# A change to a kernel

A Trainium2 kernel in raw Bass. Each change is traced through the code before it is run; then its result is given, and at the end why.

## The inputs

From the reference program:

~~~python
D_MODEL = 1024
BATCH = 1
SEQ = 256
DEPTH = 1
DEC_BATCH = 8
DEC_SEQ = 8
PAST_LEN = 2048
PAGE_SIZE = 128
MIX_WIDTH = D_MODEL
ATTN_WIDTH = MIX_WIDTH // 2
CONV_CH = MIX_WIDTH - ATTN_WIDTH
N_HEADS = 8
HEAD_DIM = ATTN_WIDTH // N_HEADS
MOBA_BLOCK = 256
MOBA_TOPK = 3
Q_CHUNK = 32
CONV_K = 31
GN_GROUPS = 8
D_FF = ((8 * D_MODEL // 3 + 255) // 256) * 256
DEEPNORM_ALPHA = (2.0 * DEPTH) ** 0.25
DEEPNORM_BETA = (8.0 * DEPTH) ** -0.25
LN_EPS = 1e-5
NEG_INF = -1e30
kernel_name = 'hymba_moba_conformer_macaron_decoder_step'
_drawn_inputs = setup_inputs
def setup_inputs(seed: int = 0) -> dict:
    key = jax.random.key(seed)
    ks = jax.random.split(key, 32)
    n_pages = PAST_LEN // PAGE_SIZE
    n_pool = (DEC_BATCH * n_pages * 5) // 4
    f32 = jnp.float32
    def nrm(k, shape, s):
        return jax.random.normal(k, shape, f32) * s
    w_in = nrm(ks[8], (DEPTH, D_MODEL, 3 * ATTN_WIDTH + 2 * CONV_CH), D_MODEL ** -0.5)
    w_in = w_in.at[:, :, 2 * ATTN_WIDTH:3 * ATTN_WIDTH].multiply(DEEPNORM_BETA)
    page_table = jax.random.permutation(ks[5], n_pool)[:DEC_BATCH * n_pages].reshape(DEC_BATCH, n_pages).astype(jnp.int32)
    return {
        'x_prompt': nrm(ks[0], (BATCH, SEQ, D_MODEL), 1.0),
        'x_sample': nrm(ks[1], (DEC_BATCH, DEC_SEQ, D_MODEL), 1.0),
        'cache_k': nrm(ks[2], (DEPTH, n_pool, N_HEADS, PAGE_SIZE, HEAD_DIM), 1.0),
        'cache_v': nrm(ks[3], (DEPTH, n_pool, N_HEADS, PAGE_SIZE, HEAD_DIM), 1.0),
        'state_conv': nrm(ks[4], (DEPTH, DEC_BATCH, CONV_K - 1, CONV_CH), 1.0),
        'page_table': page_table,
        'c_prompt': nrm(ks[6], (BATCH, D_MODEL), 1.0),
        'c_sample': nrm(ks[7], (DEC_BATCH, D_MODEL), 1.0),
        'w_ada': nrm(ks[9], (DEPTH, D_MODEL, 9 * D_MODEL), D_MODEL ** -0.5),
        'b_ada': nrm(ks[10], (DEPTH, 9 * D_MODEL), 0.02),
        'ffn1_wg': nrm(ks[11], (DEPTH, D_MODEL, D_FF), D_MODEL ** -0.5),
        'ffn1_wu': nrm(ks[12], (DEPTH, D_MODEL, D_FF), D_MODEL ** -0.5),
        'ffn1_wd': nrm(ks[13], (DEPTH, D_FF, D_MODEL), D_FF ** -0.5 * DEEPNORM_BETA),
        'w_in': w_in,
        'w_dw': nrm(ks[14], (DEPTH, CONV_K, CONV_CH), CONV_K ** -0.5),
        'b_dw': nrm(ks[15], (DEPTH, CONV_CH), 0.02),
        'gn_g': 1.0 + nrm(ks[16], (DEPTH, CONV_CH), 0.05),
        'gn_b': nrm(ks[17], (DEPTH, CONV_CH), 0.02),
        'beta_attn': 1.0 + nrm(ks[18], (DEPTH, ATTN_WIDTH), 0.05),
        'beta_conv': 1.0 + nrm(ks[19], (DEPTH, CONV_CH), 0.05),
        'w_out': nrm(ks[20], (DEPTH, MIX_WIDTH, D_MODEL), MIX_WIDTH ** -0.5 * DEEPNORM_BETA),
        'ffn2_wg': nrm(ks[21], (DEPTH, D_MODEL, D_FF), D_MODEL ** -0.5),
        'ffn2_wu': nrm(ks[22], (DEPTH, D_MODEL, D_FF), D_MODEL ** -0.5),
        'ffn2_wd': nrm(ks[23], (DEPTH, D_FF, D_MODEL), D_FF ** -0.5 * DEEPNORM_BETA),
        'ln_g': 1.0 + nrm(ks[24], (DEPTH, 3, D_MODEL), 0.05),
        'ln_b': nrm(ks[25], (DEPTH, 3, D_MODEL), 0.02),
    }
def setup_inputs(seed=0):
    import zlib
    import numpy as np
    out = dict(_drawn_inputs(seed))
    spreads = {}
    factors = {'b_dw': 8.0, 'gn_g': 7.606, 'gn_b': 22.089, 'beta_attn': 64.0, 'beta_conv': 8.0}
    for name, (base, spread) in spreads.items():
        noise = np.random.default_rng([zlib.crc32(name.encode()), seed]).standard_normal(out[name].shape)
        drawn = base * np.exp(spread * noise) if base else spread * noise
        out[name] = __import__('jax').numpy.asarray(drawn.astype(out[name].dtype))
    for name, factor in factors.items():
        out[name] = (out[name] * factor).astype(out[name].dtype)
    return out
~~~

## The kernel

This version passes the check below. Parts that the changes do not touch are left out, as marked.

~~~python
from contextlib import ExitStack
import numpy as np
import concourse.bass as bass
from concourse import mybir
F32 = mybir.dt.float32
F32R = mybir.dt.float32r
I32 = mybir.dt.int32
U32 = mybir.dt.uint32
ALU = mybir.AluOpType
ACT = mybir.ActivationFunctionType
AX = mybir.AxisListType.X
AXY = mybir.AxisListType.XY
P = 128
D = 1024
NCH = D // P
# ... lines 16 to 35 left out
UC = 256
RING = 4
UMAX = NCH * UC
CB = ST + SEQ + DB * (ST + DT)
SB = ST + DT
QG = 32
# ... lines 42 to 52 left out
C_GOUT = C_GSUM + QG
C_EPSQ = C_GOUT + P
C_N = C_EPSQ + 1
def constants():
# ... lines 57 to 59 left out
    c[:, C_LN:C_LN + P] = 1.0 / D
# ... lines 61 to 64 left out
    for r in range(9):
        c[r::QG, C_SEL + r] = 1.0
# ... lines 67 to 81 left out
    for e in range(2):
        for r_ in range(2):
            at = C_TURN + QG * (2 * e + r_)
            c[:, at:at + QG] = ((h[:, None] == 2 * (col[None, :QG] // 8) + e) & (r[:, None] == r_) & (t[:, None] == col[None, :QG] % 8))
    c[:, C_GSUM:C_GSUM + 2] = (p[:, None] // 64 == np.arange(2)[None, :]) / 64.0
    c[:, C_GOUT:C_GOUT + P] = p[:, None] % QG == col[None, :] // 64
    return c
UP1, DN1, WIN, WOUT, UP2, DN2 = (0, 8, 22), (22, 30, 12), (34, 42, 10), (44, 50, 4), (48, 54, 22), (70, 76, 12)
ADA0 = 8
KVN, KV_RING = 64, 10
KV_LAST = (0, 1, 2, 3, 4, 5, 8, 9, 0, 1, 4, 5, 2, 3)
ACT_HIGH = (8 + 2, 8 + 5)
THIRD = 6
ADAN = 9 * D // UC
# ... lines 96 to 107 stand in the diff
STATE_AT = 4
TOKENS_AT = (6, 10, 12, 18)
QUERIES_AT = 17
# ... lines 111 to 141 left out
def slot_w(phase, u):
# ... lines 143 to 146 left out
    if phase[0] == UP2[0] and u < 2:
        return 1 + u
    return u % SLOTS
def slot_before(phase, u):
# ... lines 151 to 156 left out
    if phase[0] == UP2[0] and u < 4:
        return (WOUT[0] + 1, WOUT[0] + 2, WOUT[0] + 3, UP2[0])[u]
# ... lines 159 to 163 left out
def build(nc, i, o):
    es = ExitStack()
    with es:
        def sb(name, shape, dt=F32, stack=es):
            return stack.enter_context(nc.sbuf_tensor(name, shape, dt))
        def sem(name):
            return es.enter_context(nc.semaphore(name))
        bank = es.enter_context(nc.psum_tensor("bank", [P, 8, 512], F32))
# ... lines 172 to 180 left out
        adaT = sb("adaT", [P, 72, 9])
        raw = sb("raw", [P, RING, UMAX])
        with ExitStack() as scope:
            kT = sb("kT", [P, 2, UMAX], F32, scope)
            kvw = sb("kvw", [P, 2, UMAX], F32, scope)
            araw = sb("araw", [P, 2, UMAX], F32, scope)
# ... lines 187 to 190 left out
        par1 = sb("par1", [P, 120])
# ... lines 192 to 195 left out
        cT = sb("cT", [P, NCH, QG])
        pages = sb("pages", [1, DB * NPG], I32)
        tmp = sb("tmp", [P, 4, T])
        rows = sb("rows", [P, 2, UC])
# ... lines 200 to 210 left out
        with ExitStack() as scope:
# ... lines 212 to 216 left out
            qb = sb("qb", [P, DB, NH, QG], F32, scope)
            qo = sb("qo", [P, DB, NHP, QG], F32, scope)
# ... lines 219 to 245 left out
        grow, brow = raw[:, 0, 0:D], raw[:, 0, D:2 * D]
        grow_s, brow_s = raw[:, 1, 0:D // 2], raw[:, 1, D // 2:D]
        t_mean, t_sq, t_std, t_inv = (rows[:, 1, 4 * n:4 * n + 3] for n in range(4))
        gsam = rows[:, 0, :].rearrange("p (c k) -> p c k", c=NCC)
# ... lines 250 to 253 left out
        def landed(phase, u):
            return kvw[:, u, :] if phase is WOUT and u < 2 else raw[:, (phase[1] + u) % RING, :]
        def kv_raw(kvi):
# ... lines 257 to 259 left out
            return raw[:, k, :] if k < RING else (araw, kvw)[k // 2 - 2][:, k % 2, :]
# ... lines 261 to 267 left out
        ld_c, c_t, ld_ident = sem("ld_c"), sem("c_t"), sem("ld_ident")
        own_moved, gate_moved, third_prompt, third_sample = sem("own_moved"), sem("gate_moved"), sem("third_prompt"), sem("third_sample")
        ld_con, ld_par, ld_x, ld_pages, ld_state = sem("ld_con"), sem("ld_par"), sem("ld_x"), sem("ld_pages"), sem("ld_state")
        raw_in = [sem(f"raw_in{k}") for k in range(RING)]
        kv_in = [sem(f"kv_in{k}") for k in range(KV_RING)]
        w_hi, w_lo, w_used, ada_used = sem("w_hi"), sem("w_lo"), sem("w_used"), sem("ada_used")
# ... lines 274 to 280 stand in the diff
                             "xn_ready", "x_ready"))
        rest_ready, dsq_ready, vd_ready, yd_ready, nr_ready, spread_mm, xd_ready = (
            sem(n) for n in ("rest_ready", "dsq_ready", "vd_ready", "yd_ready", "nr_ready", "spread_mm", "xd_ready"))
        g_ready = [sem("g_ready1"), sem("g_ready2")]
        silu_ready = [sem("silu_ready1"), sem("silu_ready2")]
        u_ready = [sem("u_ready1"), sem("u_ready2")]
        h_ready = [sem("h_ready1"), sem("h_ready2")]
        hh_ready = [sem("hh_ready1"), sem("hh_ready2")]
        hl_ready = [sem("hl_ready1"), sem("hl_ready2")]
        n_ready = sem("n_ready")
        dve_step, act_step, pool_step = sem("dve_step"), sem("act_step"), sem("pool_step")
        win_mm, sig_ready, glu_ready, u_out = (sem(n) for n in ("win_mm", "sig_ready", "glu_ready", "u_out"))
        tok_t, tok_out, st_t, st_in, gl_t, gl_out = (sem(n) for n in ("tok_t", "tok_out", "st_t", "st_in", "gl_t", "gl_out"))
        pad_ready, conv_ready = sem("pad_ready"), sem("conv_ready")
        ps_mm, ps_ready, pmax_ready, pexp, pp_ready, pp_t, pp_out, pv_mm, pv_out = (
            sem(n) for n in ("ps_mm", "ps_ready", "pmax_ready", "pexp", "pp_ready", "pp_t", "pp_out", "pv_mm", "pv_out"))
        q_zero, q_ready = sem("q_zero"), sem("q_ready")
        gs_copy, gsum_ready, gate_mm, nmax_ready, swap_mm, rsum_mm, ri_ready = (
            sem(n) for n in ("gs_copy", "gsum_ready", "gate_mm", "nmax_ready", "swap_mm", "rsum_mm", "ri_ready"))
        kt_ready, kt_low, kt_high, k_used, s_evac, own_ready, eb_ready, ex_ready, pt_ready, pt_evac, v_used, av_evac = (
            sem(n) for n in ("kt_ready", "kt_low", "kt_high", "k_used", "s_evac", "own_ready", "eb_ready", "ex_ready",
                             "pt_ready", "pt_evac", "v_used", "av_evac"))
        acc_ready, acc_evac, at_mm = sem("acc_ready"), sem("acc_evac"), sem("at_mm")
        conv_prompt, conv_sample = sem("conv_prompt"), sem("conv_sample")
        gm_mm, gc_ready, gq_ready, gv_mm, gs_ready, gx_ready, gy_ready = (
            sem(n) for n in ("gm_mm", "gc_ready", "gq_ready", "gv_mm", "gs_ready", "gx_ready", "gy_ready"))
        gr_ready, ge_mm = sem("gr_ready"), sem("ge_mm")
        ld_rows, centred = sem("ld_rows"), sem("centred")
        ysum_step = sem("ysum_step")
        mf_ready = sem("mf_ready")
        fold_step, fold_ready = sem("fold_step"), sem("fold_ready")
        out_t, out_row, stored = sem("out_t"), sem("out_row"), sem("stored")
        stored_early, stored_conv = sem("stored_early"), sem("stored_conv")
        N_EARLY = 2 + DB + 1
        X_AT = 1
        def mod_chunks(u):
            return range(u - 2, u) if u and u % 2 == 0 else ()
# ... lines 318 to 329 stand in the diff
            _, page = nc.values_load_multi_w_load_instructions(
                pages[0:1, NPG * b:NPG * b + NPG], engines=[engine], min_val=0, max_val=NPOOL - 1,
                skip_runtime_bounds_check_because="a page table holds indices into the pool, as the reference reads it")
            return page
        def load_pages(eng, cache, kvi, page, xs=range(4)):
            slot = kv_raw(kvi)
            for x in xs:
                src = i["cache_" + cache][0][bass.ds(page[2 * x], 1)]
# ... lines 338 to 343 left out
        def _(sp):
# ... lines 345 to 347 left out
            def load(phase, u, src, size, wait):
                if wait is not None:
                    sp.wait_ge(*wait)
                k = slot_of(phase, u)
                sp.dma_start(raw[:, k, 0:size].rearrange("p (k c) -> p k c", c=UC), src).then_inc(raw_in[k], 16)
            def w_free(phase, u, u_=RING):
                if phase is UP2 and u_ < 2:
                    return (v_used, 24 + 7 + u)
# ... lines 356 to 365 stand in the diff
                sp.dma_start(raw[:, u % RING, :].rearrange("p (k c) -> p k c", c=UC),
                             cols(i["w_ada"], slice(UC * ADA_ORDER[u], UC * ADA_ORDER[u] + UC))).then_inc(raw_in[u % RING], 16)
                if u == 1:
                    sp.dma_start(xrow[:, 0:2, :], i["x_prompt"][0].rearrange("(t p) f -> p t f", p=P)).then_inc(ld_x, 16)
                    sp.dma_start(xrow[0:NS, 2, :], i["x_sample"].rearrange("b t f -> (b t) f")).then_inc(ld_x, 16)
            def down_weights(ffn, u):
                w = i[f"ffn{ffn + 1}_wd"][0].rearrange("(k p) c -> p k c", p=P)
                nb, third = down_unit(u)
# ... lines 374 to 393 stand in the diff
            down_weights(0, 3)
            for u in range(0, DN1[2], 2):
                if u:
                    load_ada(down_ada(u), down_ada(u))
                for n in DN_LEAD[u // 2]:
                    down_weights(0, n)
            sp.dma_start(pages[:, :], i["page_table"].rearrange("b n -> (b n)").unsqueeze(0)).then_inc(ld_pages, 16)
            sp.dma_start(o["conv_sample_new"][0, :, 0:ST - DT, :], i["state_conv"][0, :, DT:ST, :]).then_inc(stored, 16)
            for u, b in enumerate(WIN_ORDER):
                load(WIN, u, cols(i["w_in"], slice(UC * b, UC * b + UC)), NCH * UC, w_free(WIN, u))
                if u == RING - 1:
                    sp.wait_ge(w_used, DN1[0] + DN1[2])
# ... lines 406 to 425 left out
            def load_wout_rows(u):
                sp.wait_ge(kt_ready, 2 * (24 + 7 + u))
                sp.dma_start(kvw[:, u, :].rearrange("p (k c) -> p k c", c=2 * UC),
                             cols(i["w_out"], slice(0, 2 * UC))[:, WOUT_ROWS[u]:WOUT_ROWS[u] + 4, :]).then_inc(wo_in[u], 16)
            for kvi in range(KVN):
# ... lines 431 to 436 left out
                if before is not None:
                    cache_b, jb, kb = kv_chunk(before)
                    sp.wait_ge(*((kt_ready, 2 * (8 * jb + kb + 1)) if cache_b == "k" else (v_used, 8 * jb + kb + 1)))
                elif kvi < RING:
                    sp.wait_ge(w_lo, WIN[0] + WIN[2] - RING + kvi + 1)
                elif kvi < 9:
# ... lines 443 to 452 left out
                    store_conv()
                if kvi == KVN - RING - 1:
                    load_wout_rows(0)
# ... lines 456 to 462 stand in the diff
            sp.wait_ge(w_lo, DN2[0] + 9)
            for dst, name in ((grow, "ln_g"), (brow, "ln_b")):
                sp.dma_start(dst, i[name][0, 2].unsqueeze(0).to_broadcast([P, D])).then_inc(ld_rows, 16)
            sp.wait_ge(w_lo, DN2[0] + 10)
            for dst, name in ((grow_s, "ln_g"), (brow_s, "ln_b")):
                for h in range(2):
                    sp.dma_start(dst[64 * h:64 * h + 64, :], i[name][0, 2, 512 * h:512 * h + 512].unsqueeze(0).to_broadcast([NS, D // 2])).then_inc(ld_rows, 16)
            for n, (tt, half) in enumerate(OUT_GROUPS):
                sp.wait_ge(out_row, n + 1)
                if tt < 2:
                    c = slice(512 * half, 512 * half + 512)
# ... lines 474 to 482 left out
        def _(pool):
            def y_sums(n):
                for q in range(1, 2 if n == 1 else 4):
# ... lines 486 to 488 left out
                    pool.tensor_tensor(tmp[:, 3, :], yT[:, 0, :] if q == 1 else tmp[:, 3, :], yT[:, q, :], ALU.add).then_inc(ysum_step, 1)
            def late_sum(n):
                pool.wait_ge(y_ready, 8 * n + 6)
                pool.wait_ge(shift_ready, n + 1)
                pool.tensor_tensor(tmp[:, 3, :], yT[:, 4, :], yT[:, 5, :], ALU.add).then_inc(ysum_step, 1)
            def square_sum(n, q):
# ... lines 495 to 497 left out
                pool.tensor_tensor(tmp[:, 2, :], tmp[:, 0, :] if q == 1 else tmp[:, 2, :], tmp[:, q % 2, :], ALU.add).then_inc(sqsum_step, 1)
# ... lines 499 to 510 left out
            for n, name in enumerate(("b_dw", "gn_g", "gn_b", "beta_attn", "beta_conv")):
# ... lines 512 to 514 left out
            pool.wait_ge(ada_out, FOLD)
            sc = adaT[:, :, :].rearrange("p (s k n) r -> p s k n r", s=3, k=3)[:, 1:3, 1]
            sh = adaT[:, :, :].rearrange("p (s k n) r -> p s k n r", s=3, k=3)[:, 1:3, 0]
# ... lines 518 to 526 left out
            pool.tensor_scalar(par1[:, 96:112], par1[:, 96:112], ALPHA, None, ALU.mult).then_inc(fold_ready, 1)
            norm(0)
            pool.wait_ge(w_used, DN1[0] + DN1[2])
# ... lines 530 to 536 left out
            for c in range(1, NCC):
# ... lines 538 to 543 left out
                for k in range(THIRD if c == 3 else 0, TAPS):
# ... lines 545 to 550 left out
                    if k:
                        pool.wait_ge(pool_step, steps)
                        last = k == TAPS - 1
                        pool.tensor_tensor(acc_c, acc_c, to, ALU.add).then_inc(conv_ready if last else pool_step, 1)
# ... lines 555 to 559 left out
        def _(act):
            def hi(phase, u, size=NCH * UC, more=0):
                k = (phase[1] + u) % RING
                if phase is WOUT and u < 2:
# ... lines 564 to 569 left out
                if phase is WIN and u == 0:
                    act.wait_ge(ada_used, ADAN)
                if phase is WOUT and u < 2:
                    act.wait_ge(k_used, 32)
                if phase is WOUT and u == 2:
# ... lines 575 to 582 left out
            act.activation(cT[:, :, 0:9].rearrange("p k r -> p r k"), bank[:, 0, 384:456].rearrange("p (r k) -> p r k", r=9), ACT.Silu).then_inc(c_silu, 1)
            def ada_rows(a, a_, b=4):
                act.wait_ge(ada_used, a + 1)
                if a_ >= 2:
                    act.wait_ge(ada_t, a - 1)
                act.copy(rows[:, a_ % 2, :], bank[:, b + a_ % 2, 0:UC]).then_inc(ada_row, 1)
# ... lines 589 to 592 left out
            for u in range(ADA0):
                ada_rows(u, u)
# ... lines 595 to 601 left out
                split_m(u)
            hi(UP1, 0)
            split_m(ADA0)
# ... lines 605 to 611 stand in the diff
                            hi(phase, n, more=2 * (pair - pair_))
                        else:
                            hi_down(down, n - phase[2])
                    for cc in range(2):
                        if cc == 0:
                            act.wait_ge(gr, pair + 1)
                        else:
                            act.wait_ge(w_used, phase[0] + 2 * pair + 1)
                        if pair_:
                            act.wait_ge(hr, 2 * pair + cc - 1)
# ... lines 622 to 629 stand in the diff
                        act.copy(hh[:, bass.ds(2 * pair + cc, 1), :].rearrange("p a t -> p (a t)"), tmp[:, 2 + cc, :]).then_inc(hhr, 1)
# ... lines 631 to 638 stand in the diff
                    act.wait_ge(yc_ready, 2 * n + q // 2 + 1)
                else:
                    act.wait_ge(y_ready, 8 * n + q + 1)
                if q >= 2:
                    act.wait_ge(sqsum_step, 5 * n + max(q - 2, 1))
# ... lines 644 to 651 stand in the diff
                        hi(nxt, u + SLOTS - phase[2])
                    if u == 7:
                        for q in range(4):
# ... lines 655 to 658 left out
            def next_x(n, q):
                at = 8 * n + q
                act.activation(xT[:, q, :], yT[:, q, :], ACT.Identity, scale=par1[:, 72 + at:73 + at], bias=par1[:, 96 + at:97 + at]).then_inc(x_ready, 1)
            def norm(n, first, meanwhile=lambda: None):
                act.wait_ge(ld_con, 16)
                act.activation(warm[:, :], con[:, C_EPS:C_EPS + 1], ACT.Sqrt)
                for q in range(first, NCH):
# ... lines 666 to 695 left out
            up(0, UP1, DN1)
            down(DN1, WIN, 0)
# ... lines 698 to 883 left out
            hi(UP2, 0)
            for q in range(4):
                square(1, q)
            hi(UP2, 1)
            norm(1, 4, lambda: hi(UP2, 2))
            up(1, UP2, DN2)
# ... lines 890 to 897 left out
        def _(dve):
            step = [0]
            def link(ins):
                ins.then_inc(dve_step, 1)
                step[0] = step[0] + 1
                dve.wait_ge(dve_step, step[0])
            def lo(phase, u, size=NCH * UC, more=0):
# ... lines 905 to 909 left out
            dve.memset(cT[:, :, :], 0.0).then_inc(c_zero, 1)
            dve.wait_ge(par_t, 1)
            dve.tensor_copy(par1[:, :], bank[:, 1, 0:120]).then_inc(par_ready, 1)
# ... lines 913 to 915 left out
            one = par1[:, 0:72].rearrange("p (a b n) -> p a b n", a=3, b=3)[:, :, 1, :]
            link(dve.tensor_scalar(one, one, 1.0, None, ALU.add))
            def ada_turn(a, a_, b=6):
                dve.wait_ge(ada_t, a + 1)
# ... lines 920 to 925 stand in the diff
            def samples(ap):
                return ap[:, SEQ:T].rearrange("p (b t) -> p b t", b=DB)
            def vec(sub, kind, n):
                return adaT[:, (3 * sub + kind) * NCH + n, :]
            def per_seq(v):
                return v[:, 1:9].unsqueeze(2).to_broadcast([P, DB, DT])
            def modulate(sub, n):
                x, y = xT[:, n, :], yT[:, n, :]
                sc, sh = vec(sub, 1, n), vec(sub, 0, n)
                dve.tensor_scalar(y[:, 0:SEQ], x[:, 0:SEQ], sc[:, 0:1], sh[:, 0:1], ALU.mult, ALU.add)
                link(dve.tensor_tensor(samples(y), samples(x), per_seq(sc), ALU.mult))
                dve.tensor_tensor(samples(y), samples(y), per_seq(sh), ALU.add).then_inc(m_ready, 1)
# ... lines 938 to 940 left out
            def add_residual(sub, n, src, ready):
                dve.wait_ge(*ready)
                g = vec(sub, 2, n)
                dve.scalar_tensor_tensor(yT[:, n, 0:SEQ], src[:, 0:SEQ], g[:, 0:1], xT[:, n, 0:SEQ], ALU.mult, ALU.add)
                link(dve.tensor_tensor(samples(yT[:, n, :]), samples(src), per_seq(g), ALU.mult))
# ... lines 946 to 952 stand in the diff
                            lo(phase, n, more=2 * (pair - pair_))
                        else:
# ... lines 955 to 970 stand in the diff
                        f = bass.ds(2 * pair + cc, 1)
                        dve.tensor_tensor(hl[:, f, :].rearrange("p a t -> p (a t)"), tmp[:, 2 + cc, :],
                                          hh[:, f, :].rearrange("p a t -> p (a t)").bitcast(F32), ALU.subtract).then_inc(hlr, 1)
                up_pairs(dve, body)
            def shift(n):
                sums = bank[:, NORM_BANKS[n][0]:NORM_BANKS[n][0] + 1, 0:T].to_broadcast([P, 2, T])
                dve.wait_ge(shift_ready, n + 1)
                for q in (0, 1):
                    y = yT[:, 2 * q:2 * q + 2, :]
                    dve.scalar_tensor_tensor(y, sums, -2.0, y, ALU.mult, ALU.add).then_inc(yc_ready, 1)
                for q in (2, 3):
                    x = xT[:, 2 * q:2 * q + 2, :]
                    dve.scalar_tensor_tensor(x, sums, -2.0, x, ALU.mult, ALU.add).then_inc(xs_ready, 1)
                dve.wait_ge(xs_ready, 2 * n + 2)
            def down(sub, phase, nxt, n0):
                dve.wait_ge(*((ax_ready, 1) if sub == 0 else (x_ready, 16)))
                for u in range(phase[2]):
# ... lines 988 to 990 left out
                        shift(sub)
                    if u + SLOTS < phase[2]:
# ... lines 993 to 1000 stand in the diff
                            add_residual(sub, n, bank[:, 4 + 2 * (nb % 2) + cc, :],
                                         (n_ready, n0 + nb + 1) if cc == 0 else (w_used, phase[0] + u + 1))
                            if nxt is not None and last and cc == 0:
                                lo(nxt, u + SLOTS - phase[2])
                            if nxt is None and last and cc == 0:
                                dve.wait_ge(ysum_step, 4 * sub + 4)
                                dve.wait_ge(y_ready, 8 * sub + 7)
                                dve.tensor_tensor(tmp[:, 3, :], tmp[:, 3, :], yT[:, 6, :], ALU.add).then_inc(ysum_step, 1)
                                dve.wait_ge(sqsum_step, 5 * sub + 5)
                                dve.wait_ge(sq_ready, 8 * sub + 7)
                                dve.tensor_tensor(tmp[:, 2, :], tmp[:, 2, :], tmp[:, 0, :], ALU.add).then_inc(sqsum_step, 1)
            def norm(n, after=lambda: None):
                d = bank[:, NORM_BANKS[n][1]:NORM_BANKS[n][1] + 1, 0:T].to_broadcast([P, 2, T])
# ... lines 1014 to 1027 left out
                def scale(q0, q1):
                    y = yT[:, q0:q1, :].rearrange("p c (g t) -> p c g t", g=2)
                    dve.wait_ge(yd_ready, 4 * n + q0 // 2 + 1)
                    dve.tensor_tensor(y, y, scales.unsqueeze(1).to_broadcast([P, q1 - q0, 2, NSPREAD]), ALU.mult).then_inc(xn_ready, q1 - q0)
                def samples_of(q0, q1):
# ... lines 1033 to 1036 left out
                    def rows_of(v):
                        return v[:, n, q0:q1, 1:9].unsqueeze(3).to_broadcast([P, n_q, DB, DT])
                    link(dve.tensor_tensor(sample_part(uT), sample_part(yT), rows_of(fold_g), ALU.mult))
                    dve.tensor_tensor(sample_part(uT), sample_part(uT), rows_of(fold_b), ALU.add).then_inc(m_ready, n_q)
# ... lines 1041 to 1054 left out
            for u in range(ADA0 + 1):
                if u >= 1:
                    ada_turn(u - 1, u - 1)
                if u == 2:
                    dve.wait_ge(x_in, 6)
                if mod_chunks(u):
                    dve.wait_ge(ada_out, u)
                for n in mod_chunks(u):
                    modulate(0, n)
                for n in mod_chunks(u):
                    low(n, n + 1)
# ... lines 1066 to 1072 stand in the diff
            norm(0, lambda: lo(WIN, 2))
            dve.wait_ge(ada_out, ADAN)
            half_gate(2)
            def conv_taps(c, first, last, on_prompt, on_sample):
                sum_c = yT[:, NCC + c, :]
                for k in range(first, last):
                    sam = cbuf[:, c, ST + SEQ:CB].rearrange("p (b k) -> p b k", b=DB)[:, :, k:k + DT]
                    w = dwT[:, NCC * k + c:NCC * k + c + 1]
                    if k == 0:
                        dve.wait_ge(x_ready, 8)
                        dve.tensor_scalar(sum_c[:, 0:SEQ], cbuf[:, c, k:k + SEQ], w, par2[:, c:c + 1], ALU.mult, ALU.add).then_inc(on_prompt, 1)
                        dve.tensor_scalar(samples(sum_c), sam, w, par2[:, c:c + 1], ALU.mult, ALU.add).then_inc(on_sample, 1)
                    else:
                        dve.wait_ge(on_prompt, k)
                        dve.scalar_tensor_tensor(sum_c[:, 0:SEQ], cbuf[:, c, k:k + SEQ], w, sum_c[:, 0:SEQ], ALU.mult, ALU.add).then_inc(on_prompt, 1)
                        dve.wait_ge(on_sample, k)
                        dve.scalar_tensor_tensor(samples(sum_c), sam, w, samples(sum_c), ALU.mult, ALU.add).then_inc(on_sample, 1)
            def first_taps(first, last):
                conv_taps(0, first, last, conv_prompt, conv_sample)
            def prompt_scores(h):
# ... lines 1093 to 1096 left out
                dve.scalar_tensor_tensor(sc, con[:, C_REL:C_REL + 384], 2.0 ** -(h + 1), bank[:, 6, 0:384], ALU.mult, ALU.add).then_inc(ps_ready, 1)
# ... lines 1098 to 1100 left out
            def prompt_probs(h):
                dve.wait_ge(pexp, h + 1)
                link(dve.reciprocal(pr[:, h % 3, :], pz[:, h % 3, :]))
                dve.tensor_scalar(ps_[:, h % 3, 0:P], ps_[:, h % 3, 0:P], pr[:, h % 3, 0:1], None, ALU.mult)
                dve.tensor_scalar(ps_[:, h % 3, P:3 * P], ps_[:, h % 3, P:3 * P], pr[:, h % 3, 1:2], None, ALU.mult).then_inc(pp_ready, 1)
            for u, b in enumerate(WIN_ORDER):
                for cc in range(2):
# ... lines 1108 to 1125 left out
                    if head_scored(slot - 1) is not None:
                        prompt_probs(head_scored(slot - 1))
                    if head_scored(slot) is not None:
                        prompt_scores(head_scored(slot))
            def score_chunk(j, g):
# ... lines 1131 to 1140 left out
                dve.scalar_tensor_tensor(sc, con[:, C_POS:C_POS + 512], con[:, C_M:C_M + 1], sbk, ALU.mult, ALU.add).then_inc(s_evac, 1)
# ... lines 1142 to 1252 left out
            for u in range(WOUT[2]):
# ... lines 1254 to 1256 left out
                for cc in range(2):
                    n = 2 * u + cc
                    add_residual(1, n, bank[:, 2 * (u % 2) + cc, :], (n_ready, 4 + u + 1) if cc == 0 else (w_used, WOUT[0] + u + 1))
                    if n == 3:
                        for q in (2, 3):
                            dve.wait_ge(ysum_step, 4 + q - 1)
                            dve.wait_ge(y_ready, 8 + q + 1)
                            dve.tensor_tensor(tmp[:, 3, :], tmp[:, 3, :], yT[:, q, :], ALU.add).then_inc(ysum_step, 1)
# ... lines 1265 to 1270 left out
            def centre_rows(n):
# ... lines 1272 to 1275 left out
                c = slice(512 * half, 512 * half + 512)
                dve.scalar_tensor_tensor(yrow[:, tt, c], bank[:, OUT_BANKS[n], :], t_mean[:, tt:tt + 1], grow[:, c] if tt < 2 else grow_s,
                                         ALU.subtract, ALU.mult).then_inc(centred, 1)
            def scale_rows(n):
                tt, half = OUT_GROUPS[n]
                dve.wait_ge(centred, n + 1)
                c = slice(512 * half, 512 * half + 512)
                dve.scalar_tensor_tensor(yrow[:, tt, c], yrow[:, tt, c], t_inv[:, tt:tt + 1], brow[:, c] if tt < 2 else brow_s,
                                         ALU.mult, ALU.add).then_inc(out_row, 1)
            dve.wait_ge(rest_ready, 3)
            link(dve.tensor_copy(t_mean, bank[:, 0:3, 0]))
            link(dve.tensor_tensor(t_sq, t_mean, t_mean, ALU.mult))
# ... lines 1288 to 1291 left out
            link(dve.reciprocal(t_inv, t_std))
# ... lines 1293 to 1297 left out
        def _(pe):
# ... lines 1299 to 1317 left out
            def ada_turn(a, a_, b=6):
                pe.wait_ge(ada_row, a + 1)
                if a_ >= 2:
                    pe.wait_ge(ada_out, a - 1)
                for cc in range(2):
                    ins = pe.matmul(bank[:, b + a_ % 2, 9 * cc:9 * cc + 9], rows[:, a_ % 2, P * cc:P * cc + P], con[:, C_SEL:C_SEL + 9],
                                    start=True, stop=True)
                ins.then_inc(ada_t, 1)
            def ada_product(a, a_, src, arrived, b=4):
                pe.wait_ge(*arrived)
                if a_ >= 2:
                    pe.wait_ge(ada_row, a - 1)
                for kk in range(NCH):
# ... lines 1331 to 1338 stand in the diff
            pe.wait_ge(c_silu, 1)
            for u in range(ADA0):
                ada_product(u, u, raw[:, u % RING, :], (raw_in[u % RING], 16 * (u // RING + 1)))
                if u == 1:
                    turn_params()
                if u >= 1:
                    ada_turn(u - 1, u - 1)
                if u == X_AT:
                    turn_x()
                if 3 <= u < ADA0 - 1:
                    keep_clock_early(6)
            ada_turn(ADA0 - 1, ADA0 - 1)
            keep_clock_early(6)
            def product(b, slot, cc, parts, start=True, stop=True, ready=None):
                for n, (kk, h_, l_) in enumerate(parts):
                    if ready is not None:
                        ready(n)
                    c = slice(UC * kk + P * cc, UC * kk + P * cc + P)
# ... lines 1357 to 1360 left out
            def products(targets, parts, ready, start=True, stop=True):
                for n, (kk, h_, l_) in enumerate(parts):
                    ready(n)
                    for b, slot, cc, done in targets:
                        c = slice(UC * kk + P * cc, UC * kk + P * cc + P)
# ... lines 1366 to 1371 left out
            def modulated_products(targets, mh0, ml0):
                def high(q):
                    pe.wait_ge(mh_ready, mh0 + q + 1)
                    for b, slot, cc, done in targets:
                        c = slice(UC * q + P * cc, UC * q + P * cc + P)
                        pe.matmul(bank[:, b, 0:T], wh(slot)[:, c], mh[:, q, :], start=q == 0, stop=False)
                        pe.matmul(bank[:, b, 0:T], wl(slot)[:, c], mh[:, q, :], start=False, stop=False)
                def rest(q, target):
                    b, slot, cc, done = target
                    c = slice(UC * q + P * cc, UC * q + P * cc + P)
                    return pe.matmul(bank[:, b, 0:T], wh(slot)[:, c], ml[:, q, :], start=False, stop=q == NCH - 1)
                for p in range(NCH // 2):
# ... lines 1384 to 1390 left out
                pe.wait_ge(ml_ready, ml0 + NCH)
                for target in targets:
                    rest(NCH - 2, target)
                    rest(NCH - 1, target).then_inc(target[3], 1)
            def first_unit(slot, done, w0, ml0):
                pe.wait_ge(w_hi, w0 + 1)
                for q in range(NCH):
                    pe.wait_ge(ml_ready, ml0 + q + 1)
                    for cc in range(2):
                        c = slice(UC * q + P * cc, UC * q + P * cc + P)
# ... lines 1401 to 1403 left out
                for q in range(NCH):
                    for cc in range(2):
                        c = slice(UC * q + P * cc, UC * q + P * cc + P)
                        ins = pe.matmul(bank[:, cc, 0:T], wl(slot)[:, c], mh[:, q, :], start=False, stop=q == NCH - 1)
                        if q == NCH - 1:
                            ins.then_inc(done[cc], 1)
            def m_parts(order):
# ... lines 1411 to 1417 stand in the diff
                                           24, ml0)
                        return
                    for x in range(2):
                        u, u_ = 2 * pair + x, 2 * pair_ + x
                        if pair_ == 0 and x == 0:
                            first_unit(slot_w(phase, u_), (gr, w_used), phase[0], ml0)
                        pe.wait_ge(w_lo, phase[0] + u + 1)
                        for cc in range(2):
                            if pair_:
                                pe.wait_ge((sr, hr)[x], 2 * pair + cc - 1)
# ... lines 1428 to 1440 stand in the diff
                pe.matmul(bank[:, NORM_BANKS[n][0], 0:T], lnones, tmp[:, 3, :], start=True, stop=True).then_inc(shift_ready, 1)
            def down(ffn, phase, n0):
                hlr = hl_ready[ffn]
                if ffn == 0:
                    pe.wait_ge(silu_ready[0], NF)
# ... lines 1446 to 1454 stand in the diff
                    for cc in range(2):
                        if nb >= 2 and third == 0:
                            pe.wait_ge(y_ready, n0 + 2 * (nb - 2) + cc + 1)
                        ready = (lambda n: pe.wait_ge(hlr, 8 * third + n + 1)) if nb == 0 and cc == 0 else None
                        parts = [(kk, hh[:, 8 * third + kk, :], hl[:, 8 * third + kk, :]) for kk in range(DN_CHUNKS[third])]
                        ins = product(4 + 2 * (nb % 2) + cc, slot_w(phase, u), cc, parts, start=third == 0, stop=third == 2, ready=ready)
                        if cc:
                            ins.then_inc(w_used, 1)
                        elif third == 2:
# ... lines 1464 to 1471 stand in the diff
            def norm(n):
                _, full, rest, sq, out = NORM_BANKS[n]
                def spread(b, src, part):
                    for g in range(2):
                        ins = pe.matmul(bank[HG * g:HG * g + HG, b, 0:NSPREAD], lnones[:, 0:HG], src[:, NSPREAD * g:NSPREAD * g + NSPREAD],
                                        start=part == 0, stop=part == 2)
# ... lines 1478 to 1499 left out
            up(0, UP1, 0)
            down(0, DN1, 0)
# ... lines 1502 to 1507 stand in the diff
            def turn_state():
                pe.wait_ge(ld_state, 32)
# ... lines 1510 to 1540 left out
            def prompt_qk(h):
                r = slice(64 * (h % 2), 64 * (h % 2) + 64)
# ... lines 1543 to 1554 left out
            def prompt_pv(h):
# ... lines 1556 to 1559 left out
                r = slice(64 * (h % 2), 64 * (h % 2) + 64)
# ... lines 1561 to 1823 left out
    arrays, ins, outs = {}, {}, {}
# ... lines 1825 to 1827 left out
        ins[name] = nc.dram_tensor(f"in_{name}", a.shape, mybir.dt.from_np(a.dtype), kind="ExternalInput").ap()
# ... lines 1829 to 1833 left out
~~~

## The check

Each version is built for the chip and then run in the instruction-level simulator with its race detector on. The run must end, and the outputs must be finite and agree with the reference within bounds. A version can fail by a data race, a semaphore race, a deadlock, NaN or inf, wrong values, a read of memory that it has not written, or a refusal by the build. The simulator fills memory that was never written with NaN and refuses most reads of bytes that still belong to an earlier tile.

## Change 1, to the kernel above

~~~diff
--- before.py
+++ after.py
@@ -96,12 +96,14 @@
 ADA_DN = ADAN - 6
 FOLD = 32
 ADA_ORDER = [0, 4, 1, 5, 2, 6, 3, 7]
+SLABS = 4
 DN_CHUNKS = (8, 8, 6)
 DN_LEAD = ((4,), (5,), (6, 7), (8, 9), (10, 11), ())
 def down_unit(n):
     return n // 3, n % 3
 def down_ada(u):
     return ADA_DN + u // 2
+ADA_DONE = {2: 6, 10: 0}
 def down_size(u):
     return DN_CHUNKS[u % 3] * UC
 WIN_ORDER = [8, 6, 4, 0, 2, 5, 1, 3, 9, 7]
@@ -274,7 +276,7 @@
         ada_in = [sem("ada_in0"), sem("ada_in1")]
         wo_in = [sem("wo_in0"), sem("wo_in1")]
         par_t, x_t, c_zero, c_silu, par_ready, x_in = (sem(n) for n in ("par_t", "x_t", "c_zero", "c_silu", "par_ready", "x_in"))
-        ada_row, ada_t, ada_out = (sem(n) for n in ("ada_row", "ada_t", "ada_out"))
+        ada_row, ada_t, ada_flip, ada_out = (sem(n) for n in ("ada_row", "ada_t", "ada_flip", "ada_out"))
         m_ready, mh_ready, ml_ready, ax_ready, y_ready = (sem(n) for n in ("m_ready", "mh_ready", "ml_ready", "ax_ready", "y_ready"))
         shift_ready, xs_ready, mean_ready, yc_ready, sq_ready, sqsum_step, var_ready, std_ready, xn_ready, x_ready = (
             sem(n) for n in ("shift_ready", "xs_ready", "mean_ready", "yc_ready", "sq_ready", "sqsum_step", "var_ready", "std_ready",
@@ -318,12 +320,14 @@
         block = es.enter_context(nc.Block())
         def up_pairs(eng, body):
             for pair in range(3):
-                body(pair, pair)
+                body(pair, pair, 0)
             with eng.Fori(0, 3) as g:
-                body(3 + 2 * g, 3)
-                body(4 + 2 * g, 4)
-            body(9, 9)
-            body(10, 10)
+                body(3 + 2 * g, 3, g)
+                body(4 + 2 * g, 4, g)
+            body(9, 9, 0)
+            body(10, 10, 0)
+        def part_of(a_, g=0):
+            return a_ // SLABS + g
         def ada_count(a):
             return 8 * (a - ADA0 - a % 2) + 16
         def page_numbers(b, engine=mybir.EngineType.SP):
@@ -356,10 +360,12 @@
                 return (w_lo, phase[0] + u - RING + 1) if phase[0] + u_ >= RING else (ada_used, ADA0 + u - RING + 1)
             def cols(w, c):
                 return w[0].rearrange("(k p) c -> p k c", p=P)[:, :, c]
-            def load_ada(a, a_):
+            def load_ada(a, a_, g=0):
                 if a_ >= ADA0 + 2:
                     sp.wait_ge(ada_used, a - 1)
-                sp.dma_start(araw[:, a_ % 2, :].rearrange("p (k c) -> p k c", c=UC), cols(i["w_ada"], bass.ds(UC * a, UC))).then_inc(ada_in[a_ % 2], 16)
+                n = 2 * (a_ % SLABS)
+                sp.dma_start(araw[:, a_ % 2, :].rearrange("p (k c) -> p k c", c=D),
+                             cols(i["w_ada"], bass.ds(D * part_of(a_, g), D))[:, n:n + 2, :]).then_inc(ada_in[a_ % 2], 16)
             for u in range(ADA0):
                 if u >= RING:
                     sp.wait_ge(ada_used, u - RING + 1)
@@ -374,20 +380,20 @@
                 n = DN_CHUNKS[third]
                 phase = (DN1, DN2)[ffn]
                 load(phase, u, w[:, 8 * third:8 * third + n, UC * nb:UC * nb + UC], n * UC, w_free(phase, u))
-            def load_up(phase, ffn):
-                def body(pair, pair_):
-                    for x, w in enumerate((i[f"ffn{ffn + 1}_wg"], i[f"ffn{ffn + 1}_wu"])):
-                        load(phase, 2 * pair_ + x, cols(w, bass.ds(UC * pair, UC)), NCH * UC, w_free(phase, 2 * pair + x, 2 * pair_ + x))
-                        if ffn == 0 and pair_ == 10 and x == 1:
-                            down_weights(0, 0)
-                            down_weights(0, 1)
-                        if ffn == 0 and pair_:
-                            load_ada(ADA0 + 2 * pair + x, ADA0 + 2 * pair_ + x)
-                    if ffn == 0 and pair_ == 0:
-                        for x in range(2):
-                            load_ada(ADA0 + x, ADA0 + x)
-                up_pairs(sp, body)
-            load_up(UP1, 0)
+            def load_pair(phase, ffn, pair, pair_):
+                for x, w in enumerate((i[f"ffn{ffn + 1}_wg"], i[f"ffn{ffn + 1}_wu"])):
+                    load(phase, 2 * pair_ + x, cols(w, bass.ds(UC * pair, UC)), NCH * UC, w_free(phase, 2 * pair + x, 2 * pair_ + x))
+            def load_first_up(pair, pair_, g):
+                for x in range(2):
+                    load_ada(ADA0 + 2 * pair + x, ADA0 + 2 * pair_ + x, g)
+                if pair_ < 9:
+                    load_pair(UP1, 0, pair + 2, pair_ + 2)
+                elif pair_ == 9:
+                    down_weights(0, 0)
+                    down_weights(0, 1)
+            load_pair(UP1, 0, 0, 0)
+            load_pair(UP1, 0, 1, 1)
+            up_pairs(sp, load_first_up)
             down_weights(0, 2)
             load_ada(down_ada(0), down_ada(0))
             sp.dma_start(con[:, C_LN:C_N], i["consts"][:, C_LN:C_N]).then_inc(ld_con, 16)
@@ -456,7 +462,7 @@
             load_wout_rows(1)
             for u in range(2, WOUT[2]):
                 load(WOUT, u, cols(i["w_out"], slice(UC * u, UC * u + UC)), NCH * UC, (v_used, 24 + u + 1))
-            load_up(UP2, 1)
+            up_pairs(sp, lambda pair, pair_, g: load_pair(UP2, 1, pair, pair_))
             store_values()
             for u in range(DN2[2]):
                 down_weights(1, u)
@@ -605,7 +611,7 @@
             hi(UP1, 1)
             def up(ffn, phase, down):
                 gr, sr, hr, hhr = g_ready[ffn], silu_ready[ffn], h_ready[ffn], hh_ready[ffn]
-                def body(pair, pair_):
+                def body(pair, pair_, g):
                     def hi_next(n):
                         n += 2 * pair_
                         if n < phase[2]:
@@ -622,8 +628,6 @@
                         act.activation(tmp[:, cc, :], bank[:, cc, 0:T], ACT.Silu).then_inc(sr, 1)
                     if ffn == 0 or pair_:
                         hi_next(2)
-                    if ffn == 0:
-                        ada_rows(ADA0 + 2 * pair, ADA0 + 2 * pair_)
                     hi_next(3)
                     for cc in range(2):
                         act.wait_ge(hr, 2 * pair + cc + 1)
@@ -631,8 +635,6 @@
                     if ffn == 1 and pair_ == 0:
                         for q in range(4, NCH):
                             next_x(1, q)
-                    if ffn == 0:
-                        ada_rows(ADA0 + 2 * pair + 1, ADA0 + 2 * pair_ + 1)
                 up_pairs(act, body)
             def square(n, q):
                 if q < 4:
@@ -644,8 +646,6 @@
                 act.activation(tmp[:, q % 2, :], yT[:, q, :], ACT.Square).then_inc(sq_ready, 1)
             def down(phase, nxt, n):
                 for u in range(phase[2]):
-                    if phase is DN1 and u % 2 == 0:
-                        ada_rows(down_ada(u), down_ada(u), b=0)
                     if u + SLOTS < phase[2]:
                         hi_down(phase, u + SLOTS)
                     elif nxt is not None:
@@ -920,6 +920,12 @@
                 at = 2 * (ADA_ORDER[a] if isinstance(a, int) and a < len(ADA_ORDER) else a)
                 dve.tensor_tensor(adaT[:, bass.ds(at, 2), :], bank[:, b + a_ % 2, 0:18].rearrange("p (c r) -> p c r", c=2),
                                   par1[:, bass.ds(at, 2)].unsqueeze(2).to_broadcast([P, 2, 9]), ALU.add).then_inc(ada_out, 1)
+            def ada_part(part, b):
+                dve.wait_ge(ada_used, SLABS * part + SLABS)
+                dve.transpose(rows[:, 0, :], bank[:, b, 0:UC]).then_inc(ada_flip, 1)
+                dve.wait_ge(ada_flip, part - 1)
+                dve.tensor_tensor(adaT[:, bass.ds(NCH * part, NCH), :], rows[:, 0, :].rearrange("p (n r) -> p n r", r=QG)[:, :, 0:9],
+                                  par1[:, bass.ds(NCH * part, NCH)].unsqueeze(2).to_broadcast([P, NCH, 9]), ALU.add).then_inc(ada_out, SLABS)
             def half_gate(sub):
                 g = adaT[:, (3 * sub + 2) * NCH:(3 * sub + 3) * NCH, :]
                 link(dve.tensor_scalar(g, g, 0.5, None, ALU.mult))
@@ -946,7 +952,7 @@
                 dve.tensor_tensor(samples(yT[:, n, :]), samples(yT[:, n, :]), samples(xT[:, n, :]), ALU.add).then_inc(y_ready, 1)
             def up(ffn, phase, down):
                 sr, ur, hr, hhr, hlr = silu_ready[ffn], u_ready[ffn], h_ready[ffn], hh_ready[ffn], hl_ready[ffn]
-                def body(pair, pair_):
+                def body(pair, pair_, g):
                     def lo_next(n):
                         n += 2 * pair_
                         if n < phase[2]:
@@ -955,16 +961,14 @@
                             lo_down(down, n - phase[2])
                     if ffn == 0 or pair_:
                         lo_next(2)
-                    if ffn == 0 and pair_:
-                        ada_turn(ADA0 + 2 * pair - 1, ADA0 + 2 * pair_ - 1)
+                    if ffn == 0 and pair_ and pair_ % 2 == 0:
+                        ada_part(part_of(ADA0 + 2 * pair_ - 1, g), 6)
                     for cc in range(2):
                         dve.wait_ge(sr, 2 * pair + cc + 1)
                         dve.wait_ge(*((ur, pair + 1) if cc == 0 else (w_used, phase[0] + 2 * pair + 2)))
                         if pair_:
                             dve.wait_ge(hlr, 2 * pair + cc - 1)
                         dve.tensor_tensor(tmp[:, 2 + cc, :], bank[:, 2 + cc, 0:T], tmp[:, cc, :], ALU.mult).then_inc(hr, 1)
-                    if ffn == 0:
-                        ada_turn(ADA0 + 2 * pair, ADA0 + 2 * pair_)
                     lo_next(3)
                     for cc in range(2):
                         dve.wait_ge(hhr, 2 * pair + cc + 1)
@@ -993,8 +997,8 @@
                         lo_down(phase, u + SLOTS)
                     elif nxt is not None and not last:
                         lo(nxt, u + SLOTS - phase[2])
-                    if phase is DN1 and u % 2 == 0:
-                        ada_turn(down_ada(u), down_ada(u), b=2)
+                    if phase is DN1 and u in ADA_DONE:
+                        ada_part(part_of(down_ada(u)), ADA_DONE[u])
                     if third == 2:
                         for cc in range(2):
                             n = 2 * nb + cc
@@ -1066,7 +1070,6 @@
             lo(UP1, 0)
             lo(UP1, 1)
             up(0, UP1, DN1)
-            ada_turn(ADA_DN - 1, ADA_DN - 1)
             dve.wait_ge(ada_out, 12)
             half_gate(0)
             down(0, DN1, WIN, 0)
@@ -1331,8 +1334,18 @@
                     g = QG * (kk % 4)
                     ins = pe.matmul(bank[g:g + QG, b + a_ % 2, 0:UC], cT[:, kk, :], src[:, UC * kk:UC * kk + UC], start=kk < 4, stop=kk >= 4)
                 ins.then_inc(ada_used, 1)
-            def ada_later(a, a_, b=4):
-                ada_product(a, a_, araw[:, a_ % 2, :], (ada_in[a_ % 2], 8 * (a - a_) + ada_count(a_)), b)
+            def ada_later(a, a_, b=6):
+                pe.wait_ge(ada_in[a_ % 2], 8 * (a - a_) + ada_count(a_))
+                s = a_ % SLABS
+                if s == 0:
+                    pe.wait_ge(ada_out, a)
+                slab = araw[:, a_ % 2, :].rearrange("p (k n q) -> p k n q", k=2, n=NCH)
+                for kk in range(2):
+                    for g in range(4):
+                        q = slice(QG * g, QG * g + QG)
+                        ins = pe.matmul(bank[q, b, 0:UC].rearrange("p (n q) -> p n q", q=QG), cT[:, 2 * s + kk, :], slab[:, kk, :, q],
+                                        start=s == 0 and kk == 0, stop=s == SLABS - 1 and kk == 1)
+                ins.then_inc(ada_used, 1)
             def keep_clock_early(count):
                 for _ in range(count):
                     pe.matmul(bank[:, 3, 0:P], ident, ident, start=True, stop=True)
@@ -1411,7 +1424,7 @@
                 return [(kk, mh[:, kk, :], ml[:, kk, :]) for kk in order]
             def up(ffn, phase, ml0):
                 gr, sr, ur, hr = g_ready[ffn], silu_ready[ffn], u_ready[ffn], h_ready[ffn]
-                def body(pair, pair_):
+                def body(pair, pair_, g):
                     if pair_ == 0 and ffn == 1:
                         pe.wait_ge(w_lo, phase[0] + 2)
                         modulated_products([(2 * x + cc, slot_w(phase, x), cc, ((gr, ur)[x], w_used)[cc]) for x in range(2) for cc in range(2)],
@@ -1428,13 +1441,10 @@
                             if pair_ or x:
                                 ins = product(2 * x + cc, slot_w(phase, u_), cc, m_parts(range(NCH)))
                                 ins.then_inc((gr, ur)[x] if cc == 0 else w_used, 1)
-                            if ffn == 0 and cc == 0 and (pair_ or x):
-                                ada_turn(ADA0 + u - 1, ADA0 + u_ - 1)
-                        if ffn == 0:
-                            ada_later(ADA0 + u, ADA0 + u_)
+                    if ffn == 0:
+                        for x in range(2):
+                            ada_later(ADA0 + 2 * pair + x, ADA0 + 2 * pair_ + x)
                 up_pairs(pe, body)
-                if ffn == 0:
-                    ada_turn(ADA_DN - 1, ADA_DN - 1)
             def shift(n):
                 pe.wait_ge(ld_con, 16)
                 pe.wait_ge(ysum_step, 4 * n + 3)
@@ -1446,9 +1456,9 @@
                 for u in range(phase[2]):
                     nb, third = down_unit(u)
                     if ffn == 0 and u % 2 == 0:
-                        ada_later(down_ada(u), down_ada(u), b=0)
+                        ada_later(down_ada(u), down_ada(u), b=6 if part_of(down_ada(u)) == 7 else 0)
                     if ffn == 0 and nb == 1 and third == 0:
-                        pe.wait_ge(ada_out, ADA_DN)
+                        pe.wait_ge(ada_out, 32)
                     pe.wait_ge(w_lo, phase[0] + u + 1)
                     if u == 9:
                         pe.wait_ge(yc_ready, 4 * ffn + 2)
@@ -1464,8 +1474,6 @@
                             ins.then_inc(n_ready, 1)
                         if u == 7 and cc == 0:
                             shift(2 * ffn)
-                    if ffn == 0 and u % 2 == 0:
-                        ada_turn(down_ada(u), down_ada(u), b=2)
             def keep_clock(b, count):
                 for _ in range(count):
                     pe.matmul(bank[:, b, 0:T], lnones, con[:, C_REL:C_REL + T], start=True, stop=True)
@@ -1502,6 +1510,7 @@
             pe.wait_ge(ld_con, 16)
             norm(0)
             pe.wait_ge(w_lo, WIN[0] + 2)
+            pe.wait_ge(ada_out, ADAN)
             modulated_products([(2 * u + cc, slot_w(WIN, u), cc, (win_mm, w_used)[cc]) for u in range(2) for cc in range(2)], 8, 8)
             def evacuated(u, cc):
                 return ((u_out, glu_ready, sig_ready)[win_kind(u)], win_count(u, cc))
~~~

### Trace

1. Hunks in order.
 - New `SLABS = 4` and `ADA_DONE = {2: 6, 10: 0}`; new semaphore `ada_flip`.
 - `up_pairs` passes `g`; `part_of` gives `a_ // 4 + g`.
 - `load_ada` brings two k-chunks of 1024 columns into `araw[:, a_ % 2]`.
 - SP runs the UP1 loads two pairs ahead (`load_first_up`, `raw`, `ada_in`).
 - ACT loses its `ada_rows` in `up` and `down`.
 - DVE gets `ada_part`: transpose of a PSUM bank into `rows[:, 0, :]`, then an add into `adaT`. It loses the later `ada_turn` calls.
 - PE's `ada_later` accumulates four slabs into bank 6 (part 8 in bank 0). The later PE `ada_turn` calls go; waits on `ada_out` at 32 and ADAN are set.

2. Units and parts. ADAN is 9*1024/256 = 36, so units 8..35 form parts 2..8. For unit 8, `part_of` is 2 and n = 0; for unit 11, part 2 and n = 6. In the loop, pair 3+2g uses a_ = 14 and gives part 3+g, while the real a is 14+4g, whose quotient by 4 is also 3+g. In `down`, `down_ada(0)` = 30 is part 7, slab 2; `down_ada(10)` = 35 is part 8, slab 3. The slot holds 2*1024 = UMAX = 2048 elements, so the DMA shapes agree.

3. Does the transposed layout reach the right cells? `slab` is [p, k=2, n=8, q=128]. The matmul takes columns 128n+32g+q and writes partitions 32g..32g+31 at free 32n+q. Its weights are `cT[:, 2 * s + kk, :]`, matching rows of slab s. The Trainium skill (VectorE) gives transposition in independent 32x32 blocks, so `rows[32g+q, 32n+r]` holds row r, column 128n+32g+q. Taking `[:, :, 0:9]` gives adaT index 8*part+n at partition 32g+q. The bias `par1[8*part+n]` matches. Rows 9..31 of `cT` are zeroed by the memset behind `c_zero`, so nothing unwritten is transposed.

4. Do the start flags destroy a partial sum? `start` is true only for s == 0 and kk == 0, once for each g. The Trainium skill (PSUM) says the flag clears a bank on the quadrants written, so the four g groups do not disturb each other. During `up`, the product targets are banks 0..3, and the removed code alone used 4..7. Bank 6 is therefore untouched between slabs. Output width is 256 fp32, within a bank.

5. Bank 6 reuse. At s == 0 `pe.wait_ge(ada_out, a)`: unit 8 waits for 8, met by the eight early turns, whose last reads of banks 6 and 7 precede that count. Unit 12 waits for 12, which `ada_part(2)` supplies with its increment of 4. In the loop unit 16+4g waits for 16+4g, supplied by part 3+g. Unit 28 waits for 28, supplied by part 6. Each count is posted after the transpose read the bank.

6. Does `ada_part` wait for the right unit? At pair 2: unit 11, part 2, `ada_used` 12. At pair 4+2g: a_ = 15, part 3+g, `ada_used` 16+4g. At pair 10: part 6, 28. `ada_flip` waits are part-1: 1 for part 2, 5 for part 6, 7 for part 8; one flip per part, one producer. The read of `rows` follows that wait, as the Trainium skill requires for a same-engine read after write.

7. Old users of `rows[:, 0, :]`. ACT's write and PE's read for unit 6 come before `ada_t` 7, which DVE's early `ada_turn` awaited. A later transpose waits on `ada_used` for a part whose first unit waited on `ada_out` of the previous part, so the previous add has read its bytes.

8. Deadlock in `up`? DVE at pair 2 waits for PE's end of pair 1, which needs DVE only through pair 0 (`hr`) and the earlier `lo`. PE's end of pair 2 waits for DVE's `ada_part` at pair 2, ahead of DVE's own products. SP: pairs 0 and 1 fill slots 0..3; body 0 loads ada 8 and 9, then pair 2 behind `w_lo` 1 and 2. Body 1 waits `ada_used` 9, posted at PE's end of pair 0, whose weights and slab are already issued. Middle trip, pair 4+2g: `load_pair` takes pair 6+2g with slot index 8+12+x, equal modulo 4 to the real one. Body 8 loads pair 10; body 9 loads down units 0 and 1; body 10 only ada 28 and 29. No cycle appears.

9. `ada_in` counts: unit 8 waits 16, unit 10 waits 32, and the loop adds 8*(a - a_). Load a waits `ada_used` a-1, so one DMA per semaphore is in flight and the slot's reader is done.

10. The down phase. PE unit 31 at u=2 completes part 7 in bank 6, while nb=0 uses banks 4 and 5. Before u=3 starts banks 6 and 7, PE waits `ada_out` 32 = 8 + 6*4. DVE posts it at u=2 and needs `ada_used` 32. Part 8 starts in bank 0 at u=4; ACT's last reads of bank 0 are covered by `pe.wait_ge(silu_ready[0], NF)`. Between u=4 and u=10 the other PE write is `shift` at u=7 into `NORM_BANKS[0][0]`, a value in omitted lines. The replaced code restarted bank 0 at u=8 with no wait on the readers of that shift, so a shift in bank 0 would already have raced there.

11. Consumers by count. `half_gate(0)` needs part 2: 12. The Pool fold needs parts 3, 4, 6 and 7: FOLD = 32. `half_gate(2)` needs part 8: 36 = ADAN. ACT's wait for `ada_used` ADAN is still met by PE at u=10, before which ACT is not needed for anything placed behind it.

12. Can PE write bank 0 while DVE flips part 8? The WIN products into banks 0..3 follow the new `pe.wait_ge(ada_out, ADAN)`. `norm(0)` comes earlier on PE; its banks, and the waits of its matmuls, are in omitted lines. Its final sums need chunks 6 and 7, posted by DVE after the flip at u=10, but an early spread into bank 0 cannot be excluded.

13. Operands. The DVE transpose reads fp32 PSUM, one tensor input, and writes SBUF with both dimensions divisible by 32; the add has both inputs in SBUF at partition 0. PE moves 256 columns. The increment of 4 has a like in `then_inc(xn_ready, q1 - q0)`.

14. Forecast: the layout, counts and ring orders close. The riskiest access is the transpose of bank 0 for part 8, closed toward WIN by the ADAN wait and left open only toward unseen norm banks. A pass is expected; a data race there is the remaining danger.

Verdict before the run: it passes the check (chance of passing: 71 in 100).

### Result

The version passed the check. It also gave the right result on a Trainium2 chip.

## Why change 1 passed

A near version failed with a data race:

~~~text
RaceCondition: Single-core race (core 0)
READ(rows) without proper synchronization with prior op WRITE(rows) which is DVE instruction #89, but this READ is only synchronized with DVE instructions through #84.
Prior Instruction I-4271 : DVE StreamTranspose wait:S[ada_used]>=R[DVE_tmp_4268] out=[dt.float32@rows_set:[[512, 128], [1, 256]]] in=[dt.float32@bank_set+3072:[[4096, 128], [1, 256]]]  update:S[dve_step]++1
Current Instruction I-4273 : DVE TensorTensor out=[dt.float32@adaT_set:R[DVE_tmp_4284][[648, 128], [1, 72]]] in=[dt.float32@rows_set:[[512, 128], [32, 8], [1, 9]], dt.float32@par1_set:R[DVE_tmp_4278][[120, 128], [1, 8], [0, 9]]] op=AluOpType.add  update:S[ada_out]+=4
~~~

From that version to this one:

~~~diff
--- before.py
+++ after.py
@@ -277,5 +277,5 @@
         wo_in = [sem("wo_in0"), sem("wo_in1")]
         par_t, x_t, c_zero, c_silu, par_ready, x_in = (sem(n) for n in ("par_t", "x_t", "c_zero", "c_silu", "par_ready", "x_in"))
-        ada_row, ada_t, ada_out = (sem(n) for n in ("ada_row", "ada_t", "ada_out"))
+        ada_row, ada_t, ada_flip, ada_out = (sem(n) for n in ("ada_row", "ada_t", "ada_flip", "ada_out"))
         m_ready, mh_ready, ml_ready, ax_ready, y_ready = (sem(n) for n in ("m_ready", "mh_ready", "ml_ready", "ax_ready", "y_ready"))
         shift_ready, xs_ready, mean_ready, yc_ready, sq_ready, sqsum_step, var_ready, std_ready, xn_ready, x_ready = (
@@ -923,5 +923,6 @@
             def ada_part(part, b):
                 dve.wait_ge(ada_used, SLABS * part + SLABS)
-                link(dve.transpose(rows[:, 0, :], bank[:, b, 0:UC]))
+                dve.transpose(rows[:, 0, :], bank[:, b, 0:UC]).then_inc(ada_flip, 1)
+                dve.wait_ge(ada_flip, part - 1)
                 dve.tensor_tensor(adaT[:, bass.ds(NCH * part, NCH), :], rows[:, 0, :].rearrange("p (n r) -> p n r", r=QG)[:, :, 0:9],
                                   par1[:, bass.ds(NCH * part, NCH)].unsqueeze(2).to_broadcast([P, NCH, 9]), ALU.add).then_inc(ada_out, SLABS)
~~~

The easiest place to break was inside `ada_part`: the add reads `rows[:, 0, :]` just after the transpose writes it, both on DVE. The Trainium skill's VectorE page says program order does not make such a read safe; a semaphore wait is needed.

`ada_part` is also traced inside the `Fori` of `up_pairs`, at `pair_` 4, and runs there three times, for parts 3, 4 and 5. Its wait must therefore grow with the trip. `dve.wait_ge(ada_flip, part - 1)` does: one flip per part from part 2, and values 1, then 2+g in the loop, then 5, 6 and 7.

The near version used `link`. Its `step[0]` is a Python count that rises once while the body is traced, yet the chip increments `dve_step` on every trip. The wait value is right on the first trip and already met on the later ones, so the add may start before its own transpose has finished.

The message names that pair: StreamTranspose I-4271, updating `dve_step`, and TensorTensor I-4273, synchronized only through #84 while the write is #89. Register-held offsets such as `R[DVE_tmp_4284]` place it in the loop. A later trip is likely; the message does not print the trip.

The trace in hindsight. The forecast was right. Step 6 decided it: it took `ada_flip` as one flip per part and matched the wait `part - 1`, citing the same-engine rule. It printed 1, 5 and 7; the loop trips give 2, 3 and 4, and part 7 gives 6, all consistent. It did not set this against `link`, whose constant would fail in the loop.

Steps 10 and 12 rested on left-out lines, the value of `NORM_BANKS` and the waits in `norm`. The passing run settles for the checker that no race arises in bank 0 there, and the chip run gave the right result.

To carry over. When a helper that waits on a build-time count, such as `link`, is called from a body traced once in a hardware loop, check that the wait value advances with the trip; a count built from the loop index, as in `part - 1` here, does.
